# A change to a kernel

A Trainium2 kernel in raw Bass. Each change is traced through the code before it is run; then its result is given, and at the end why.

## The inputs

From the reference program:

~~~python
D_MODEL = 1024
BATCH = 1
SEQ = 256
DEPTH = 1
CHUNK = 64
MEM_LEN = 256
FOX_HEADS = 8
FOX_HEAD_DIM = 64
FOX_WIDTH = FOX_HEADS * FOX_HEAD_DIM
POOL_WIDTH = D_MODEL - FOX_WIDTH
POOL_WINDOWS = (2, 4, 8, 16)
POOL_GROUPS = len(POOL_WINDOWS)
POOL_GROUP_DIM = POOL_WIDTH // POOL_GROUPS
IN_COLS = 3 * FOX_WIDTH + POOL_WIDTH + FOX_HEADS
MEM_HEADS = 4
MEM_HEAD_DIM = 128
MEM_WIDTH = MEM_HEADS * MEM_HEAD_DIM
D_FF = ((-(-8 * D_MODEL // 3) + 255) // 256) * 256
Q_BLOCK = 128
EPS = 1e-6
SB_WIDTH = D_MODEL // 2
SB_HEAD_DIM = 64
SB_HEADS = SB_WIDTH // SB_HEAD_DIM
ML_WIDTH = D_MODEL - SB_WIDTH
ML_HEADS = 4
ML_HEAD_DIM = ML_WIDTH // ML_HEADS
MIX_WIDTH = SB_WIDTH + ML_WIDTH
CONV_WIDTH = 4
IN_SIZES = (SB_WIDTH, SB_WIDTH, SB_WIDTH, 2 * ML_WIDTH, ML_WIDTH, ML_WIDTH, ML_HEADS, ML_HEADS)
IN_WIDTH = 3 * SB_WIDTH + 4 * ML_WIDTH + 2 * ML_HEADS
PEER_HEADS = 8
PEER_NKEYS = 128
PEER_EXPERTS = PEER_NKEYS * PEER_NKEYS
PEER_TOPK = 16
PEER_QDIM = 256
N_MOD = 6
def setup_inputs(seed=0):
    out = dict(first_inputs(seed))
    for name, value in second_inputs(seed + 1).items():
        if name != "x":
            out[name + "_2"] = value
    return out
def setup_inputs(seed=0):
    import zlib
    import numpy as np
    out = dict(_drawn_inputs(seed))
    spreads = {}
    factors = {'g_q_fox': 3.58,
     'g_k_fox': 3.631,
     'g_mem_q': 6.003,
     'g_mem_kv': 4.35,
     'g_q_mem': 5.512,
     'g_k_mem': 5.226,
     'g_norm1_2': 6.336,
     'b_igate_2': 64.0,
     'g_q_sb_2': 8.0,
     'g_k_sb_2': 23.821,
     'g_out_sb_2': 47.427,
     'g_out_ml_2': 64.0,
     'g_norm2_2': 14.076}
    for name, (base, spread) in spreads.items():
        noise = np.random.default_rng([zlib.crc32(name.encode()), seed]).standard_normal(out[name].shape)
        drawn = base * np.exp(spread * noise) if base else spread * noise
        out[name] = __import__('jax').numpy.asarray(drawn.astype(out[name].dtype))
    for name, factor in factors.items():
        out[name] = (out[name] * factor).astype(out[name].dtype)
    return out
~~~

## The kernel

This version passes the check below. Parts that the changes do not touch are left out, as marked.

~~~python
import numpy as np
from contextlib import ExitStack
import concourse.bass as bass
from concourse import mybir
P = 128
S = 256
TB = S // P
D = 1024
KT = D // P
SLAB = 2048
FOX_H, FOX_D = 8, 64
FOX_A = FOX_D + 2
POOL_WINDOWS = (2, 4, 8, 16)
MEM_H, MEM_D = 4, 128
D_FF = 2816
FF_C = 256
FF_N = D_FF // FF_C
SB_H, SB_D = 8, 64
ML_H, ML_D = 4, 128
# ... lines 20 to 25 left out
EPS = 1e-6
# ... lines 27 to 29 left out
    row, col = i[:, None], i[None, :]
# ... lines 31 to 35 left out
    parts = {
        "ident": (row == col), "ones": np.ones((P, P)), "iota": np.broadcast_to(col, (P, P)),
        "fox_mask": np.where(col <= row, 0, -BIG),
        "ml_mask": np.where(row <= col, 0, -BIG),
        "sb_keep": (row < col),
        "sb_mask": np.where(row < col, 0, BIG),
# ... lines 42 to 48 left out
        self.eng, self.sem, self.n = eng, sem, 0
# ... lines 50 to 53 left out
    def after(self, n=None):
        n = self.n if n is None else n
        if n:
            self.eng.wait_ge(self.sem, n)
NSLOT = 4
OUT_ORDER = (1, 0), (1, 1), (0, 0), (0, 1)
def slab_order():
    order = [("w_mem_kv", j) for j in range(4)] + [("w_in", j) for j in range(8)]
# ... lines 62 to 72 left out
S_KV, S_IN, S_OUT, S_MQ, S_MO, S_FF, S_IN2, S_OUT2, S_PQ, S_EU, S_EV, S_END = (
# ... lines 74 to 78 left out
    return min(NSTEP, max(0, (s - GATE_FROM + 1) * 3 // 2))
# ... lines 80 to 88 stand in the diff
    "heads_copied": (("mem_kT_made", 2), ("fox_qT_made", 4), ("fox_kT_made", 4), ("mem_qT_made", 2),
# ... lines 90 to 119 left out
def program(nc, a, out):
    f32, f32r, bf16, u32 = mybir.dt.float32, mybir.dt.float32r, mybir.dt.bfloat16, mybir.dt.uint32
    ALU, ACT, AX = mybir.AluOpType, mybir.ActivationFunctionType, mybir.AxisListType
    PE, DVE, ACTE, POOL, SP = nc.tensor, nc.vector, nc.scalar, nc.gpsimd, nc.sync
    ctx = ExitStack()
    with ctx:
# ... lines 126 to 131 left out
        xh = sb("x_hi", [P, KT, S], f32r)
        xl = sb("x_lo", [P, KT, S], f32r)
# ... lines 134 to 139 left out
        ones = sb("ones", [P, P])
# ... lines 141 to 144 left out
        cols = sb("columns", [P, 256])
        stat = sb("statistics", [P, 64])
# ... lines 147 to 149 left out
        ps = ctx.enter_context(nc.psum_tensor("psum", [P, 8, 512], f32))
        made = {}
        def sem(name):
            name = SHARED.get(name, (name, 0))[0]
            if name not in made:
                made[name] = ctx.enter_context(nc.semaphore(name))
            return made[name]
        def after(name, n):
            return sem(name), SHARED.get(name, (name, 0))[1] + n
# ... lines 159 to 164 left out
        def slab_done(eng, n):
            eng.wait_ge(slab_used[n % NSLOT], n // NSLOT + 1)
# ... lines 167 to 175 left out
        def banks(b, n):
            return ps[:, b:b + n, :].rearrange("p b n -> p (b n)")
        def parts(slot, k, n):
            shape = dict(k=k, n=n)
            return tuple(t[:, slot, :].rearrange("p (k n) -> p k n", **shape) for t in (slab_hi, slab_lo))
        CM, CKV, CQ, CF = 0, 8, 16, 24
        C_FOXQ, C_FOXK, C_MEMQ, C_MEMK, C_PS = 32, 33, 34, 35, 36
        C_CT, C_SC, C_N1, C_N2, C_ADA, C_SBQ, C_SBK, C_CONV = 41, 49, 57, 65, 73, 121, 122, 124
        C_G1, C_G2, C_BG = 156, 164, 172
        A_MKT, A_MV, A_V, A_PIN, A_QT, A_KT, A_P, A_PT, A_MIX = 0, 1024, 2048, 3072, 4096, 6144, 8192, 12288, 15360
        gm = arena[:, 14336:16384].rearrange("p (b n) -> p b n", b=TB)
        NORM_AT = {MEM: 4096, MIX: 8192, MEMQ: 8192, FFN: 12288, MIX2: 7208, PEER: 8192}
        xs_of = lambda i: carve(NORM_AT[i], TB, D)
        full_of = lambda i: carve(NORM_AT[i] + TB * D, KT, S)
        norm_src = {MEM: gm, MIX: h, MEMQ: h, FFN: h, MIX2: h, PEER: h}
# ... lines 191 to 204 left out
        ada, ada_raw = carve(0, 3, SLAB), carve(6144, 3, SLAB)
        B_VSB, B_OML, B_VML, B_CV, B_PRE, B_QT, B_KT, B_QN, B_Y, B_ST = (
            0, 1024, 2048, 3088, 5136, 7208, 9256, 11304, 13352, 15400)
        COLS = S + P
# ... lines 209 to 229 left out
        g1, g1_diag, g1_y = carve(B_CV, D), carve(B_CV + 1024, KT, P), carve(B_QN, TB, D)
# ... lines 231 to 266 left out
            SP.dma_start(cols[:, 0:192], a["cols"]).then_inc(sem("columns_loaded"), 16)
            SP.dma_start(ident[:], a["ident"]).then_inc(sem("columns_loaded"), 16)
            SP.dma_start(ones[:], a["ones"]).then_inc(sem("columns_loaded"), 16)
# ... lines 270 to 347 left out
        def gpsimd_program():
# ... lines 349 to 355 stand in the diff
                POOL.wait_ge(*after("variance_made", k + 1))
                POOL.tensor_tensor(stat[:, at0:at0 + n], stat[:, at0:at0 + n], minus_half[:, 0:n],
                                   ALU.pow).then_inc(sem("rstd_made"), 1)
        def tensor_program():
            def mm(out, lhsT, rhs, start=True, stop=True):
                return PE.matmul(out, lhsT, rhs, start=start, stop=stop)
            def tr(out, in_):
                return PE.transpose(out, in_, ident[0:in_.shape[0], 0:in_.shape[0]])
            def mm3(out, ah, al, bh, bl, start, stop):
                mm(out, ah, bh, start, False)
                mm(out, ah, bl, False, False)
                return mm(out, al, bh, False, stop)
            def take(n):
                slot = n % NSLOT
                PE.wait_ge(hi_made[slot], n // NSLOT + 1)
                PE.wait_ge(lo_made[slot], n // NSLOT + 1)
# ... lines 372 to 411 stand in the diff
                                  bl[:, k % 4, col], xh[:, k, :], xl[:, k, :], k == 0, k == KT - 1)
                        if m == 3 and k == 3:
                            used(ins, n)
# ... lines 415 to 421 left out
            def head_transposes(name, of, n_heads, bank, n_rows):
                for b in range(n_heads // 2):
                    for j in range(2):
                        for tb in range(TB):
# ... lines 426 to 451 stand in the diff
            PE.wait_ge(*after("block1_constants_loaded", 48))
            mm(ps[:, 7, 16:24], upto, fl[:, 0, :])
            mm(ps[:, 7, 24:32], ones[:], fl[:, 0, :], True, False)
            mm(ps[:, 7, 24:32], upto, fl[:, 1, :], False, True).then_inc(sem("forget_sums_made"), 1)
# ... lines 456 to 505 left out
            PE.wait_ge(*after("pool_x_lo", 1))
# ... lines 507 to 516 stand in the diff
            for tb in range(TB):
# ... lines 518 to 529 left out
            for hh in range(MEM_H):
                o = ps[:, 4 + hh // 2, (hh % 2) * S:(hh % 2) * S + S]
                for mb in range(TB):
# ... lines 533 to 548 stand in the diff
                    for k in range(2):
                        for half in range(2):
                            cut = slice(half * 512, half * 512 + 512)
# ... lines 552 to 568 stand in the diff
                        ins = tr(ps[:, 6, k * S + tb * P:k * S + tb * P + P], hid[:, tb, k * P:k * P + P])
# ... lines 570 to 581 stand in the diff
            small_products().then_inc(sem("ml_gates_made"), 1)
# ... lines 583 to 676 left out
            PE.wait_ge(*after("gate1_diagonal_made", 1))
# ... lines 678 to 687 stand in the diff
                for m in range(4):
                    col = slice(m * P, m * P + P)
                    for k in range(4):
                        kk = 4 * half + k
# ... lines 692 to 695 left out
            def queries(c):
                if c >= 2:
# ... lines 698 to 704 stand in the diff
            for c in range(4):
# ... lines 706 to 770 left out
        def scalar_program():
            A = Chain(ACTE, sem("scalar_chain"))
            def hi(*numbers):
                for n in numbers:
                    slot = n % NSLOT
                    ACTE.wait_ge(raw_loaded[slot], 16 * (n // NSLOT + 1))
# ... lines 777 to 790 stand in the diff
                    ACTE.activation(dst[:, 2 * b:2 * b + 2, :],
                                    ps[0:n_rows, bank + b, :].rearrange("p (h n) -> p h n", h=2), ACT.Copy,
                                    scale=gain).then_inc(sem(name), 1)
# ... lines 794 to 799 left out
# ... lines 800 to 814 stand in the diff
            ACTE.activation(mksq, banks(4, 2).rearrange("p (h d) -> p h d", d=MEM_D), ACT.Square).then_inc(
                sem("mem_k_squared"), 1)
            slab_done(ACTE, S_KV + 3)
# ... lines 818 to 825 stand in the diff
# ... lines 826 to 850 left out
            for k, tb in enumerate((1, 0)):
# ... lines 852 to 854 left out
                for hh in range(FOX_H):
                    ACTE.activation(prob[:, tb, hh, 0:ns], sc[:, hh], ACT.Exp, bias=stat[:, at0 + hh:at0 + hh + 1],
                                    accum_out=stat[:, at0 + FOX_H + hh:at0 + FOX_H + hh + 1]).then_inc(
                        sem("fox_exp_made"), 1)
            for b in range(4):
                ACTE.wait_ge(*after("fox_weights_transposed", b + 1))
                ACTE.activation(pT0[:, 2 * b:2 * b + 2, :], ps[:, b, :].rearrange("p (h n) -> p h n", h=2),
                                ACT.Copy).then_inc(sem("fox_weightsT_copied"), 1)
# ... lines 863 to 872 stand in the diff
                sem("mem_q_squared"), 1)
            heads_out("mem_q_transposed", mqT, MEM_H, 2, P, cols[:, C_MEMQ:C_MEMQ + 1], "mem_qT_made")
            for tb in range(TB):
                at0 = 24 * tb
                sc = banks(4 + 2 * tb, 2).rearrange("p (h n) -> p h n", h=MEM_H)
                ACTE.wait_ge(*after("mem_max_made", tb + 1))
                for hh in range(MEM_H):
                    ACTE.activation(mprob[:, tb, hh], sc[:, hh], ACT.Exp, bias=stat[:, at0 + hh:at0 + hh + 1],
                                    accum_out=stat[:, at0 + MEM_H + hh:at0 + MEM_H + hh + 1]).then_inc(
                        sem("mem_exp_made"), 1)
            ACTE.wait_ge(*after("mem_weights_transposed", 3))
            ACTE.activation(mpT[:, 0], banks(0, 2).rearrange("p (h n) -> p h n", h=MEM_H), ACT.Copy).then_inc(
                sem("mem_pT_copied"), 1)
            ACTE.wait_ge(*after("moT_copied", 1))
# ... lines 887 to 899 stand in the diff
                n0 = S_FF + 2 + 3 * (c - 1) if c else S_FF
# ... lines 901 to 909 left out
                else:
                    hi(24)
# ... lines 912 to 926 stand in the diff
                ACTE.wait_ge(*after("conv_edge_set", 1))
                ACTE.activation(pre[:, 4 * c:4 * c + 4, CONV - 1:], banks(2 * c, 2).rearrange("p (k n) -> p k n", k=4),
                                ACT.Copy).then_inc(sem("conv_in_copied"), 1)
# ... lines 930 to 988 left out
            def mix_out(half, bank, done_before):
                for b in (0, 1):
                    ACTE.wait_ge(*after("mix_transposed", done_before + b + 1))
                    two = slice(4 * half + 2 * b, 4 * half + 2 * b + 2)
                    ACTE.activation(xh[:, two], ps[:, bank + b, :].rearrange("p (k n) -> p k n", k=2),
                                    ACT.Copy).then_inc(sem("mix_x_hi"), 1)
# ... lines 995 to 997 left out
# ... lines 998 to 1007 stand in the diff
                    ACTE.wait_ge(*after("keys_scored", c - 1))
                ACTE.activation(qT3[c % 2], banks(2 * (c % 2), 2).rearrange("p (k n) -> p k n", k=4),
                                ACT.Copy).then_inc(sem("query_copied"), 1)
# ... lines 1011 to 1074 left out
        def vector_program():
            V = Chain(DVE, sem("vector_chain"))
            rstds = iter(range(1, len(RSTD) + 1))
            def lo(*numbers):
                for n in numbers:
                    slot = n % NSLOT
                    DVE.wait_ge(hi_made[slot], n // NSLOT + 1)
                    DVE.tensor_tensor(slab_lo[:, slot, :], raw[:, slot, :], slab_hi[:, slot, :].bitcast(f32),
                                      ALU.subtract).then_inc(lo_made[slot], 1)
            def rstd():
                k = next(rstds)
                _, n, width, at0 = RSTD[k - 1]
# ... lines 1087 to 1127 stand in the diff
                DVE.tensor_reduce(st, scratch, AX.X, ALU.add).then_inc(sem(name + "_reduced"), 1)
                DVE.wait_ge(*after(name + "_reduced", 1))
# ... lines 1130 to 1154 stand in the diff
            DVE.wait_ge(*after("forget_products_made", 1))
            DVE.wait_ge(*after("block1_constants_loaded", 48))
            DVE.tensor_tensor(fl, ps[:, 7, 0:16].rearrange("p (b h) -> p b h", b=TB),
                              bfor.unsqueeze(1).to_broadcast([P, TB, FOX_H]), ALU.add).then_inc(sem("forget_added"), 1)
# ... lines 1159 to 1201 left out
            DVE.tensor_copy(foxT, banks(6, 2).rearrange("p (k n) -> p k n", k=4)).then_inc(sem("foxT_copied"), 1)
# ... lines 1203 to 1213 stand in the diff
                at0 = 24 * tb
# ... lines 1215 to 1218 left out
            for tb in range(TB):
                at0 = 24 * tb + MEM_H
# ... lines 1221 to 1227 left out
            DVE.tensor_copy(mpT[:, 1], banks(2, 2).rearrange("p (h n) -> p h n", h=MEM_H)).then_inc(
                sem("mem_pT_copied"), 1)
            DVE.wait_ge(*after("mem_mixed", 1))
# ... lines 1231 to 1239 stand in the diff
            V.after()
# ... lines 1241 to 1248 stand in the diff
            for c in range(FF_N):
                n0 = S_FF + 2 + 3 * (c - 1) if c else S_FF
# ... lines 1251 to 1263 left out
                if 1 <= c <= KT:
# ... lines 1265 to 1268 left out
                    for n in range(3):
                        DVE.wait_ge(*after(f"ada_loaded{n}", 16 * (k + 1)))
                        if k:
# ... lines 1272 to 1290 stand in the diff
            DVE.tensor_tensor(wsm_l[:], wsm2, wsm_h[:].bitcast(f32), ALU.subtract).then_inc(sem("ml_gate_weight_lo"), 1)
            lo(S_IN2 + 5, S_IN2 + 6)
# ... lines 1293 to 1408 left out
            def mix_low(half, bank, done_before):
                for b in (0, 1):
                    DVE.wait_ge(*after("mix_x_hi", done_before + b + 1))
                    two = slice(4 * half + 2 * b, 4 * half + 2 * b + 2)
                    DVE.tensor_tensor(xl[:, two], ps[:, bank + b, :].rearrange("p (k n) -> p k n", k=2),
                                      xh[:, two].bitcast(f32), ALU.subtract).then_inc(sem("mix_x_lo"), 1)
# ... lines 1415 to 1417 left out
            def gate_diagonal(m, dst):
                return DVE.tensor_tensor(
                    dst, ident[:].unsqueeze(1).to_broadcast([P, KT, P]),
                    cols[:, C_ADA + 8 * m:C_ADA + 8 * m + 8].unsqueeze(2).to_broadcast([P, KT, P]), ALU.mult)
# ... lines 1422 to 1432 stand in the diff
                halves = range(4 * c, 4 * c + 4)
                rows = [(scores[:, tb, m, :], tv[:, tb, m, :], ti[:, tb, m, :]) for tb in range(TB) for m in halves]
# ... lines 1435 to 1622 left out
    cols = np.zeros((P, 192), f4)
# ... lines 1624 to 1637 left out
    ada = w(i["w_ada_2"]).reshape(KT, P, 3, SLAB).transpose(0, 2, 1, 3)
# ... lines 1639 to 1670 left out
~~~

## The check

Each version is built for the chip and then run in the instruction-level simulator with its race detector on. The run must end, and the outputs must be finite and agree with the reference within bounds. A version can fail by a data race, a semaphore race, a deadlock, NaN or inf, wrong values, a read of memory that it has not written, or a refusal by the build. The simulator fills memory that was never written with NaN and refuses most reads of bytes that still belong to an earlier tile.

## Change 1, to the kernel above

~~~diff
--- before.py
+++ after.py
@@ -80,9 +80,11 @@
 def gates_end(block):
     return next(s for s in range(2 * EX_N) if gates_due(s) >= (block + 1) * (GATE_T // 8))
 MEM, MIX, MEMQ, FFN, MIX2, PEER = range(6)
-RSTD = [("n", 2, D, 0), ("n", 2, D, 2), ("h", 8, MEM_D, 8), ("h", 16, FOX_D, 8), ("h", 16, FOX_D, 24), ("n", 2, D, 0),
-        ("h", 8, MEM_D, 8), ("n", 2, D, 0), ("n", 2, D, 0), ("h", 16, SB_D, 8), ("h", 16, SB_D, 24), ("h", 8, ML_D, 8),
-        ("h", 4, SB_D, 8), ("h", 4, SB_D, 12), ("h", 4, SB_D, 8), ("h", 4, SB_D, 12), ("n", 2, D, 0)]
+RSTD = [("n", 1, D, 0), ("n", 1, D, 1), ("n", 1, D, 2), ("n", 1, D, 3), ("h", 8, MEM_D, 8), ("h", 16, FOX_D, 8),
+        ("h", 16, FOX_D, 24), ("n", 1, D, 0), ("n", 1, D, 1), ("h", 8, MEM_D, 8), ("n", 1, D, 0), ("n", 1, D, 1),
+        ("n", 1, D, 0), ("n", 1, D, 1), ("h", 16, SB_D, 8), ("h", 16, SB_D, 24), ("h", 8, ML_D, 8), ("h", 4, SB_D, 8),
+        ("h", 4, SB_D, 12), ("h", 4, SB_D, 8), ("h", 4, SB_D, 12), ("n", 1, D, 0), ("n", 1, D, 1)]
+ADA_CLEAR = 10
 IN_ORDER = {
     "heads_transposed": (("mem_k_transposed", 2), ("fox_q_transposed", 4), ("fox_k_transposed", 4),
                          ("mem_q_transposed", 2), ("sb_q_transposed", 4), ("sb_k_transposed", 4)),
@@ -349,7 +351,7 @@
             POOL.memset(minus_half[:], -0.5).then_inc(sem("half_set"), 1)
             POOL.wait_ge(*after("half_set", 1))
             for k, (_, n, _, at0) in enumerate(RSTD):
-                if k == 7:
+                if k == ADA_CLEAR:
                     POOL.wait_ge(*after("mem_x_lo", 1))
                     for n3 in range(3):
                         POOL.memset(ada[:, n3, :], 0.0).then_inc(sem("ada_cleared"), 1)
@@ -372,40 +374,47 @@
                 return slot
             def used(ins, n):
                 ins.then_inc(slab_used[n % NSLOT], 1)
-            def x_ready(norm, half):
-                PE.wait_ge(*after("x_hi_made", 4 * norm + 2 * half + 2))
-                PE.wait_ge(*after("x_lo_made", 4 * norm + 2 * half + 2))
-            def x_transposes(norm, bank):
-                PE.wait_ge(*after("x_scaled", 2 * norm + 2))
+            def x_ready(norm, tb, half):
+                PE.wait_ge(*after("x_hi_made", 4 * norm + 2 * tb + half + 1))
+                PE.wait_ge(*after("x_lo_made", 4 * norm + 2 * tb + half + 1))
+            def x_transposes(norm, bank, tb):
+                PE.wait_ge(*after("x_scaled", 2 * norm + tb + 1))
                 xs = xs_of(norm)
-                for b in range(4):
-                    for k in (2 * b, 2 * b + 1):
-                        for tb in range(TB):
-                            ins = tr(ps[:, bank + b, (k % 2) * S + tb * P:(k % 2) * S + tb * P + P],
-                                     xs[:, tb, k * P:k * P + P])
-                    ins.then_inc(sem("x_transposed"), 1)
-            def half_products(bank, n, half):
-                bh, bl = parts(n % NSLOT, 4, 512)
-                for tb in range(TB):
+                for half in range(2):
                     for k in range(4):
                         kk = 4 * half + k
-                        ins = mm3(ps[:, bank + tb, :], xh[:, kk, tb * P:tb * P + P], xl[:, kk, tb * P:tb * P + P],
-                                  bh[:, k], bl[:, k], half == 0 and k == 0, half == 1 and k == 3)
-                used(ins, n)
-            def gemm_chunk(bank, n, norm=None):
+                        ins = tr(ps[:, bank + 2 * tb + half, k * P:k * P + P], xs[:, tb, kk * P:kk * P + P])
+                    ins.then_inc(sem("x_transposed"), 1)
+            def half_products(bank, n, half, tb):
+                bh, bl = parts(n % NSLOT, 4, 512)
+                for k in range(4):
+                    kk = 4 * half + k
+                    ins = mm3(ps[:, bank + tb, :], xh[:, kk, tb * P:tb * P + P], xl[:, kk, tb * P:tb * P + P],
+                              bh[:, k], bl[:, k], half == 0 and k == 0, half == 1 and k == 3)
+                if tb == TB - 1:
+                    used(ins, n)
+            def gemm_chunk(bank, n):
                 for half in range(2):
-                    if norm is not None:
-                        x_ready(norm, half)
                     take(n + half)
-                    half_products(bank, n + half, half)
+                    for tb in range(TB):
+                        half_products(bank, n + half, half, tb)
+            def normed_chunk(bank, n, norm, rows_bank):
+                x_transposes(norm, rows_bank, 0)
+                for tb in range(TB):
+                    for half in range(2):
+                        if tb == 0 and half == 1:
+                            x_transposes(norm, rows_bank, 1)
+                        x_ready(norm, tb, half)
+                        take(n + half)
+                        half_products(bank, n + half, half, tb)
             def gemm_feat(bank, n, norm=None):
                 take(n)
                 take(n + 1)
                 pq = parts(n % NSLOT, 4, 512), parts((n + 1) % NSLOT, 4, 512)
                 for m in range(4):
                     for k in range(KT):
-                        if norm is not None and m == 0 and k % 4 == 0:
-                            x_ready(norm, k // 4)
+                        if norm is not None and m == 0 and k == 0:
+                            x_ready(norm, 1, 1)
                         bh, bl = pq[k // 4]
                         col = slice(m * P, m * P + P)
                         ins = mm3(ps[:, bank + m // 2, (m % 2) * S:(m % 2) * S + S], bh[:, k % 4, col],
@@ -426,26 +435,32 @@
                             o = j * S + tb * P
                             ins = tr(ps[0:n_rows, bank + b, o:o + P], of(2 * b + j, tb))
                     ins.then_inc(sem(name), 1)
-            def out_products(n, order):
+            def out_products(n, order, tbs=range(TB)):
                 half, c = order
                 take(n)
                 bh, bl = parts(n % NSLOT, 4, 512)
-                for tb in range(TB):
+                for tb in tbs:
                     for k in range(4):
                         kk = 4 * half + k
                         ins = mm3(ps[:, 2 * tb + c, :], xh[:, kk, tb * P:tb * P + P], xl[:, kk, tb * P:tb * P + P],
                                   bh[:, k], bl[:, k], half == 1 and k == 0, half == 0 and k == 3)
-                used(ins, n)
+                    if tb == TB - 1:
+                        used(ins, n)
+                return ins
+            def last_out_products(n0):
+                for tb in range(TB):
+                    for n in (2, 3):
+                        ins = out_products(n0 + n, OUT_ORDER[n], (tb,))
+                    if tb == 0:
+                        ins.then_inc(sem("first_rows_made"), 1)
             PE.wait_ge(*after("columns_loaded", 64))
-            x_transposes(MEM, 0)
-            gemm_chunk(4, S_KV, MEM)
+            normed_chunk(4, S_KV, MEM, 0)
             gemm_chunk(6, S_KV + 2)
             PE.wait_ge(*after("mem_k_normed", 1))
             head_transposes("mem_k_transposed", lambda hh, tb: mkn[:, tb * MEM_H + hh, :], MEM_H, 0, P)
             PE.wait_ge(*after("mem_kT_made", 2))
-            x_transposes(MIX, 0)
-            gemm_chunk(0, S_IN, MIX)
             PE.wait_ge(*after("mem_v_copied", 1))
+            normed_chunk(0, S_IN, MIX, 4)
             PE.wait_ge(*after("forget_weight_lo", 1))
             small_products().then_inc(sem("forget_products_made"), 1)
             PE.wait_ge(*after("forget_logs_made", 1))
@@ -507,10 +522,8 @@
             for n in range(2):
                 out_products(S_OUT + n, OUT_ORDER[n])
             PE.wait_ge(*after("fox_x_lo", 1))
-            for n in range(2, 4):
-                out_products(S_OUT + n, OUT_ORDER[n])
-            x_transposes(MEMQ, 4)
-            gemm_chunk(0, S_MQ, MEMQ)
+            last_out_products(S_OUT)
+            normed_chunk(0, S_MQ, MEMQ, 4)
             PE.wait_ge(*after("mem_q_normed", 1))
             head_transposes("mem_q_transposed", lambda hh, tb: mqn[:, tb * MEM_H + hh, :], MEM_H, 2, P)
             PE.wait_ge(*after("mem_qT_made", 2))
@@ -533,16 +546,22 @@
                     ins = mm(o, mv[:, mb, hh * MEM_D:hh * MEM_D + MEM_D], mpT[:, mb, hh, :], mb == 0, mb == 1)
             ins.then_inc(sem("mem_mixed"), 1)
             PE.wait_ge(*after("mem_x_lo", 1))
-            for c in range(2):
-                n = S_MO + c
-                take(n)
-                bh, bl = parts(n % NSLOT, 4, 512)
-                for tb in range(TB):
+            for tb in range(TB):
+                for c in range(2):
+                    n = S_MO + c
+                    take(n)
+                    bh, bl = parts(n % NSLOT, 4, 512)
                     for k in range(4):
                         ins = mm3(ps[:, 2 * tb + c, :], xh[:, k, tb * P:tb * P + P], xl[:, k, tb * P:tb * P + P],
                                   bh[:, k], bl[:, k], k == 0, k == 3)
-                used(ins, n)
-            def add_products(n, k0, begin, stop):
+                    if tb == TB - 1:
+                        used(ins, n)
+                if tb == 0:
+                    ins.then_inc(sem("first_rows_made"), 1)
+            def spread_ada(j):
+                return mm(ps[:, 7, 2 * j:2 * j + 2], ada[:, j // 16, (j % 16) * P:(j % 16) * P + P], ones[:, 0:2])
+            def add_products(n, k0, begin, stop, ada_tiles=()):
+                rest = list(ada_tiles)
                 take(n)
                 bh, bl = parts(n % NSLOT, 2, D)
                 for tb in range(TB):
@@ -552,17 +571,28 @@
                             ins = mm3(ps[:, 2 * tb + half, :], wh[:, k0 + k, tb * P:tb * P + P],
                                       wl[:, k0 + k, tb * P:tb * P + P], bh[:, k, cut], bl[:, k, cut],
                                       begin and k == 0, stop and k == 1)
+                            for j in rest[0:3]:
+                                spread = spread_ada(j)
+                            rest = rest[3:]
+                    if stop and tb == 0:
+                        ins.then_inc(sem("first_rows_made"), 1)
                 used(ins, n)
+                if ada_tiles:
+                    spread.then_inc(sem("ada_spread"), 1)
             hid = zs[:, 512:1024].rearrange("p (b n) -> p b n", b=TB)
-            x_transposes(FFN, 4)
             for c in range(FF_N):
                 n0 = S_FF + 2 + 3 * (c - 1) if c else S_FF
                 if c:
                     PE.wait_ge(*after("ff_hidden_made", c))
-                gemm_chunk(4, n0, None if c else FFN)
                 if c:
+                    gemm_chunk(4, n0)
                     PE.wait_ge(*after("ff_hidden_lo", c))
-                    add_products(n0 + 2, 0, c == 1, False)
+                    if c == FF_N - 1:
+                        for n in range(3):
+                            PE.wait_ge(*after(f"ada_summed{n}", KT))
+                    add_products(n0 + 2, 0, c == 1, False, range(24) if c == FF_N - 1 else ())
+                else:
+                    normed_chunk(4, n0, FFN, 4)
                 PE.wait_ge(*after("ff_hidden_made", c + 1))
                 for k in range(2):
                     for tb in range(TB):
@@ -570,12 +600,13 @@
                 ins.then_inc(sem("ff_hidden_transposed"), 1)
             PE.wait_ge(*after("ff_hidden_lo", FF_N))
             add_products(S_IN2 - 1, 0, False, True)
-            for n in range(3):
-                PE.wait_ge(*after(f"ada_summed{n}", KT))
-            for j in range(48):
-                ins = mm(ps[:, 4, 2 * j:2 * j + 2], ada[:, j // 16, (j % 16) * P:(j % 16) * P + P], ones[:, 0:2])
+            for j in range(24, 48):
+                ins = spread_ada(j)
+                if j == 35:
+                    x_transposes(MIX2, 4, 0)
             ins.then_inc(sem("ada_spread"), 1)
-            x_transposes(MIX2, 0)
+            PE.wait_ge(*after("ada_added", 2))
+            x_transposes(MIX2, 4, 1)
             gemm_feat(0, S_IN2, MIX2)
             gemm_feat(2, S_IN2 + 2)
             PE.wait_ge(*after("ml_gate_weight_lo", 1))
@@ -678,10 +709,13 @@
             for half in range(2):
                 ins = mm(ps[:, 4 + half, :], ones[:], carve(B_CV + 1024, TB, 512)[:, half, :])
             ins.then_inc(sem("gate1_spread"), 1)
+            PE.wait_ge(*after("mix_x_lo", 2))
+            for n in range(2):
+                out_products(S_OUT2 + n, OUT_ORDER[n])
             PE.wait_ge(*after("mix_x_lo", 4))
-            for n in range(4):
-                out_products(S_OUT2 + n, OUT_ORDER[n])
-            x_transposes(PEER, 0)
+            last_out_products(S_OUT2)
+            for tb in range(TB):
+                x_transposes(PEER, 4, tb)
             def feature_half(bank, n, half):
                 bh, bl = parts(n % NSLOT, 4, 512)
                 take(n)
@@ -698,7 +732,7 @@
                     PE.wait_ge(*after("query_copied", c - 1))
                 for half in range(2):
                     if c == 0:
-                        x_ready(PEER, half)
+                        x_ready(PEER, 1, half)
                     feature_half(2 * (c % 2), S_PQ + 2 * c + half, half)
             PE.wait_ge(*after("sub_keys_loaded", 16))
             queries(0)
@@ -777,14 +811,18 @@
                     if n >= NSLOT:
                         ACTE.wait_ge(slab_used[slot], n // NSLOT)
                     ACTE.activation(slab_hi[:, slot, :], raw[:, slot, :], ACT.Copy).then_inc(hi_made[slot], 1)
-            def norm_squares(norm, at0):
-                for tb in range(TB):
-                    ACTE.activation(xs_of(norm)[:, tb, :], norm_src[norm][:, tb, :], ACT.Square,
-                                    accum_out=stat[:, at0 + tb:at0 + tb + 1]).then_inc(sem("norm_squared"), 1)
-            def x_hi(norm, b):
-                ACTE.wait_ge(*after("x_full", 4 * norm + b + 1))
-                two = slice(2 * b, 2 * b + 2)
-                ACTE.activation(xh[:, two], full_of(norm)[:, two], ACT.Copy).then_inc(sem("x_hi_made"), 1)
+            def norm_squares(norm, at0, tb):
+                ACTE.activation(xs_of(norm)[:, tb, :], norm_src[norm][:, tb, :], ACT.Square,
+                                accum_out=stat[:, at0 + tb:at0 + tb + 1]).then_inc(sem("norm_squared"), 1)
+            def residual_squares(norm, at0, stage, tb):
+                ACTE.wait_ge(*after("residual_added", TB * stage + tb + 1))
+                norm_squares(norm, at0, tb)
+            def x_hi(norm, tb):
+                for half in range(2):
+                    ACTE.wait_ge(*after("x_full", 4 * norm + 2 * tb + half + 1))
+                    four, rows = slice(4 * half, 4 * half + 4), slice(tb * P, tb * P + P)
+                    ACTE.activation(xh[:, four, rows], full_of(norm)[:, four, rows], ACT.Copy).then_inc(
+                        sem("x_hi_made"), 1)
             def heads_out(transposed, dst, n_heads, bank, n_rows, gain, name):
                 for b in range(n_heads // 2):
                     ACTE.wait_ge(*after(transposed, b + 1))
@@ -800,15 +838,14 @@
             nc.scalar.preload_act_table_set("natural_log_exp_and_others")
             for tb in range(TB):
                 ACTE.wait_ge(*after(f"mem_loaded{tb}", 16))
-                ACTE.activation(xs_of(MEM)[:, tb, :], gm[:, tb, :], ACT.Square,
-                                accum_out=stat[:, tb:tb + 1]).then_inc(sem("norm_squared"), 1)
-            for b in range(3):
-                x_hi(MEM, b)
+                norm_squares(MEM, 0, tb)
+            x_hi(MEM, 0)
             hi(0)
-            x_hi(MEM, 3)
+            x_hi(MEM, 1)
             hi(1, 2, 3)
             ACTE.wait_ge(*after("x_loaded", 16))
-            norm_squares(MIX, 2)
+            for tb in range(TB):
+                norm_squares(MIX, 2, tb)
             hi(4, 5)
             slab_done(ACTE, S_KV + 1)
             ACTE.wait_ge(*after("x_lo_made", 4 * MEM + 4))
@@ -818,8 +855,8 @@
             ACTE.activation(mv, ps[:, 6:8, :], ACT.Copy).then_inc(sem("mem_v_copied"), 1)
             ACTE.wait_ge(*after("columns_loaded", 64))
             heads_out("mem_k_transposed", mkT, MEM_H, 0, P, cols[:, C_MEMK:C_MEMK + 1], "mem_kT_made")
-            for b in range(4):
-                x_hi(MIX, b)
+            for tb in range(TB):
+                x_hi(MIX, tb)
             ACTE.wait_ge(*after("forget_weight_loaded", 16))
             ACTE.activation(wsm_h[:], wsm, ACT.Copy).then_inc(sem("forget_weight_hi"), 1)
             hi(6, 7)
@@ -863,10 +900,10 @@
             ACTE.wait_ge(*after("foxT_copied", 1))
             ACTE.activation(xh[:, 0:4], foxT, ACT.Copy).then_inc(sem("fox_x_hi"), 1)
             hi(14, 15, 16, 17)
-            ACTE.wait_ge(*after("residual_added", TB))
-            norm_squares(MEMQ, 0)
-            for b in range(4):
-                x_hi(MEMQ, b)
+            for tb in range(TB):
+                residual_squares(MEMQ, 0, 0, tb)
+            for tb in range(TB):
+                x_hi(MEMQ, tb)
             hi(18, 19)
             slab_done(ACTE, S_MQ + 1)
             ACTE.activation(mqsq, banks(0, 2).rearrange("p (h d) -> p h d", d=MEM_D), ACT.Square).then_inc(
@@ -887,13 +924,11 @@
             ACTE.activation(xh[:, 0:4], moT, ACT.Copy).then_inc(sem("mem_x_hi"), 1)
             sil, cc = cols[:, C_SC:C_SC + 8], cols[:, C_CT:C_CT + 8]
             ACTE.activation(sil, cc, ACT.Exp, scale=-1.0).then_inc(sem("condition_exp_made"), 1)
-            ACTE.wait_ge(*after("residual_added", 2 * TB))
-            norm_squares(FFN, 0)
-            hi(20)
-            for b in range(3):
-                x_hi(FFN, b)
-            hi(21)
-            x_hi(FFN, 3)
+            hi(20, 21)
+            for tb in range(TB):
+                residual_squares(FFN, 0, 1, tb)
+            for tb in range(TB):
+                x_hi(FFN, tb)
             hi(22)
             sg = zs[:, 0:512].rearrange("p (b n) -> p b n", b=TB)
             for c in range(FF_N):
@@ -912,15 +947,14 @@
                 ACTE.wait_ge(*after("ff_hidden_transposed", c + 1))
                 ACTE.activation(wh[:, 0:2], ps[:, 6, :].rearrange("p (k n) -> p k n", k=2), ACT.Copy).then_inc(
                     sem("ff_hidden_hi"), 1)
-            ACTE.wait_ge(*after("residual_added", 3 * TB))
             for n in range(3):
                 ACTE.wait_ge(*after(f"ada_summed{n}", KT))
-            norm_squares(MIX2, 0)
+            for tb in range(TB):
+                residual_squares(MIX2, 0, 2, tb)
             hi(S_IN2 + 2)
-            for b in range(3):
-                x_hi(MIX2, b)
+            for tb in range(TB):
+                x_hi(MIX2, tb)
             hi(S_IN2 + 3)
-            x_hi(MIX2, 3)
             hi(S_IN2 + 4)
             for c in range(2):
                 slab_done(ACTE, S_IN2 + 2 * c + 1)
@@ -998,10 +1032,10 @@
             ACTE.wait_ge(*after("gate1_spread", 1))
             ACTE.activation(g1, banks(4, 2), ACT.Copy).then_inc(sem("gate1_made"), 1)
             hi(S_OUT2 + 2, S_OUT2 + 3, S_PQ, S_PQ + 1)
-            ACTE.wait_ge(*after("residual_added", 4 * TB))
-            norm_squares(PEER, 0)
-            for b in range(4):
-                x_hi(PEER, b)
+            for tb in range(TB):
+                residual_squares(PEER, 0, 3, tb)
+            for tb in range(TB):
+                x_hi(PEER, tb)
             def query_out(c):
                 slab_done(ACTE, S_PQ + 2 * c + 1)
                 if c >= 2:
@@ -1087,41 +1121,37 @@
                 DVE.tensor_scalar(stat[:, at0:at0 + n], stat[:, at0:at0 + n], 1.0 / width, EPS, ALU.mult,
                                   ALU.add).then_inc(sem("variance_made"), 1)
                 DVE.wait_ge(*after("rstd_made", k))
-            def x_scale(norm, at0, between=()):
-                DVE.wait_ge(*after("norm_squared", 2 * norm + 2))
-                k = next(rstds)
-                DVE.tensor_scalar(stat[:, at0:at0 + TB], stat[:, at0:at0 + TB], 1.0 / D, EPS, ALU.mult,
-                                  ALU.add).then_inc(sem("variance_made"), 1)
-                lo(*between)
+            def x_variance(norm, at0, tb):
+                DVE.wait_ge(*after("norm_squared", 2 * norm + tb + 1))
+                col = stat[:, at0 + tb:at0 + tb + 1]
+                DVE.tensor_scalar(col, col, 1.0 / D, EPS, ALU.mult, ALU.add).then_inc(sem("variance_made"), 1)
+                return next(rstds)
+            def x_scale(norm, at0, tb, k):
                 DVE.wait_ge(*after("rstd_made", k))
-                for tb in range(TB):
-                    DVE.tensor_scalar(xs_of(norm)[:, tb, :], norm_src[norm][:, tb, :], stat[:, at0 + tb:at0 + tb + 1],
-                                      None, ALU.mult).then_inc(sem("x_scaled"), 1)
-            def x_low(norm, b):
-                DVE.wait_ge(*after("x_hi_made", 4 * norm + b + 1))
-                two = slice(2 * b, 2 * b + 2)
-                DVE.tensor_tensor(xl[:, two], full_of(norm)[:, two], xh[:, two].bitcast(f32),
+                DVE.tensor_scalar(xs_of(norm)[:, tb, :], norm_src[norm][:, tb, :], stat[:, at0 + tb:at0 + tb + 1],
+                                  None, ALU.mult).then_inc(sem("x_scaled"), 1)
+            def x_low(norm, tb, half):
+                DVE.wait_ge(*after("x_hi_made", 4 * norm + 2 * tb + half + 1))
+                four, rows = slice(4 * half, 4 * half + 4), slice(tb * P, tb * P + P)
+                DVE.tensor_tensor(xl[:, four, rows], full_of(norm)[:, four, rows], xh[:, four, rows].bitcast(f32),
                                   ALU.subtract).then_inc(sem("x_lo_made"), 1)
-            def x_split(norm, bank, gain, shift=None, between=()):
-                full = full_of(norm)
-                for b in range(4):
-                    two = slice(2 * b, 2 * b + 2)
-                    gain_b = gain[:, two].unsqueeze(2).to_broadcast([P, 2, S])
-                    DVE.wait_ge(*after("x_transposed", 4 * norm + b + 1))
-                    src = ps[:, bank + b, :].rearrange("p (k n) -> p k n", k=2)
-                    if shift is None:
-                        DVE.tensor_tensor(full[:, two], src, gain_b, ALU.mult).then_inc(sem("x_full"), 1)
-                    else:
-                        V(DVE.tensor_tensor(full[:, two], src, gain_b, ALU.mult))
-                        V.after()
-                        DVE.tensor_tensor(full[:, two], full[:, two],
-                                          shift[:, two].unsqueeze(2).to_broadcast([P, 2, S]),
-                                          ALU.add).then_inc(sem("x_full"), 1)
-                    if b:
-                        x_low(norm, b - 1)
-                    if b == 2:
-                        lo(*between)
-                x_low(norm, 3)
+            def x_full(norm, bank, tb, half, gain, shift):
+                four, rows = slice(4 * half, 4 * half + 4), slice(tb * P, tb * P + P)
+                full = full_of(norm)[:, four, rows]
+                of = lambda c: c[:, four].unsqueeze(2).to_broadcast([P, 4, P])
+                DVE.wait_ge(*after("x_transposed", 4 * norm + 2 * tb + half + 1))
+                src = ps[:, bank + 2 * tb + half, :].rearrange("p (k n) -> p k n", k=4)
+                if shift is None:
+                    DVE.tensor_tensor(full, src, of(gain), ALU.mult).then_inc(sem("x_full"), 1)
+                else:
+                    V(DVE.tensor_tensor(full, src, of(gain), ALU.mult))
+                    V.after()
+                    DVE.tensor_tensor(full, full, of(shift), ALU.add).then_inc(sem("x_full"), 1)
+            def x_split(norm, bank, tb, gain, shift=None):
+                for half in range(2):
+                    x_full(norm, bank, tb, half, gain, shift)
+                for half in range(2):
+                    x_low(norm, tb, half)
             def head_norm(name, src, dst, n_heads, d, at0, scratch):
                 DVE.wait_ge(*after(name + "_squared", 1))
                 st = stat[:, at0:at0 + n_heads]
@@ -1130,25 +1160,46 @@
                 rstd()
                 DVE.tensor_tensor(dst, src, st.unsqueeze(2).to_broadcast([P, n_heads, d]),
                                   ALU.mult).then_inc(sem(name + "_normed"), 1)
-            def add_residual(gate=None, rows=None):
-                for tb in range(TB):
-                    y = banks(2 * tb, 2)
-                    if gate is not None:
-                        V(DVE.tensor_tensor(rows[:, tb], y, gate, ALU.mult))
-                        V.after()
-                        y = rows[:, tb]
-                    yield DVE.tensor_tensor(h[:, tb, :], h[:, tb, :], y, ALU.add)
-            x_scale(MEM, 0)
+            def add_residual(stage, last, tb, gate=None, rows=None):
+                if tb == 0:
+                    DVE.wait_ge(*after("first_rows_made", stage + 1))
+                else:
+                    slab_done(DVE, last)
+                y = banks(2 * tb, 2)
+                if gate is not None:
+                    V(DVE.tensor_tensor(rows[:, tb], y, gate, ALU.mult))
+                    V.after()
+                    y = rows[:, tb]
+                DVE.tensor_tensor(h[:, tb, :], h[:, tb, :], y, ALU.add).then_inc(sem("residual_added"), 1)
+            def residual_norm(stage, last, norm, bank, gain, shift=None, gate=None, rows=None):
+                add_residual(stage, last, 0, gate, rows)
+                k = x_variance(norm, 0, 0)
+                x_scale(norm, 0, 0, k)
+                add_residual(stage, last, 1, gate, rows)
+                x_full(norm, bank, 0, 0, gain, shift)
+                k = x_variance(norm, 0, 1)
+                x_full(norm, bank, 0, 1, gain, shift)
+                x_low(norm, 0, 0)
+                x_scale(norm, 0, 1, k)
+                x_low(norm, 0, 1)
+                x_split(norm, bank, 1, gain, shift)
+            for tb in range(TB):
+                x_scale(MEM, 0, tb, x_variance(MEM, 0, tb))
             DVE.wait_ge(*after("columns_loaded", 64))
-            x_split(MEM, 0, cols[:, CKV:CKV + 8], between=(0,))
+            x_split(MEM, 0, 0, cols[:, CKV:CKV + 8])
+            lo(0)
+            x_split(MEM, 0, 1, cols[:, CKV:CKV + 8])
             lo(1, 2, 3)
-            x_scale(MIX, 2)
+            k = [x_variance(MIX, 2, tb) for tb in range(TB)]
+            for tb in range(TB):
+                x_scale(MIX, 2, tb, k[tb])
             lo(4, 5)
             head_norm("mem_k", banks(4, 2).rearrange("p (h d) -> p h d", d=MEM_D), mkn, 8, MEM_D, 8, mksq)
             for col, parts_, d in ((C_MEMQ, P, MEM_D), (C_FOXQ, FOX_D, FOX_D), (C_SBQ, SB_D, SB_D)):
                 ins = DVE.tensor_scalar(cols[0:parts_, col:col + 1], cols[0:parts_, col:col + 1], d ** -0.5, None, ALU.mult)
             ins.then_inc(sem("query_gains_scaled"), 1)
-            x_split(MIX, 0, cols[:, CM:CM + 8])
+            for tb in range(TB):
+                x_split(MIX, 4, tb, cols[:, CM:CM + 8])
             DVE.wait_ge(*after("forget_weight_hi", 1))
             DVE.tensor_tensor(wsm_l[:], wsm, wsm_h[:].bitcast(f32), ALU.subtract).then_inc(sem("forget_weight_lo"), 1)
             lo(6, 7)
@@ -1203,11 +1254,7 @@
             DVE.wait_ge(*after("fox_x_hi", 1))
             DVE.tensor_tensor(xl[:, 0:4], foxT, xh[:, 0:4].bitcast(f32), ALU.subtract).then_inc(sem("fox_x_lo"), 1)
             lo(14, 15, 16, 17)
-            slab_done(DVE, S_OUT + 3)
-            for ins in add_residual():
-                ins.then_inc(sem("residual_added"), 1)
-            x_scale(MEMQ, 0)
-            x_split(MEMQ, 4, cols[:, CQ:CQ + 8])
+            residual_norm(0, S_OUT + 3, MEMQ, 4, cols[:, CQ:CQ + 8])
             lo(18, 19)
             head_norm("mem_q", banks(0, 2).rearrange("p (h d) -> p h d", d=MEM_D), mqn, 8, MEM_D, 8, mqsq)
             for tb in range(TB):
@@ -1231,9 +1278,7 @@
             DVE.tensor_copy(moT, banks(4, 2).rearrange("p (k n) -> p k n", k=4)).then_inc(sem("moT_copied"), 1)
             DVE.wait_ge(*after("mem_x_hi", 1))
             DVE.tensor_tensor(xl[:, 0:4], moT, xh[:, 0:4].bitcast(f32), ALU.subtract).then_inc(sem("mem_x_lo"), 1)
-            slab_done(DVE, S_MO + 1)
-            for ins in add_residual():
-                ins.then_inc(sem("residual_added"), 1)
+            lo(20, 21)
             sil, cc = cols[:, C_SC:C_SC + 8], cols[:, C_CT:C_CT + 8]
             DVE.wait_ge(*after("condition_exp_made", 1))
             V(DVE.tensor_scalar(sil, sil, 1.0, None, ALU.add))
@@ -1241,8 +1286,7 @@
             V(DVE.reciprocal(sil, sil))
             V.after()
             t_sil = V(DVE.tensor_tensor(sil, sil, cc, ALU.mult))
-            x_scale(FFN, 0, between=(20,))
-            x_split(FFN, 4, cols[:, CF:CF + 8], between=(21,))
+            residual_norm(1, S_MO + 1, FFN, 4, cols[:, CF:CF + 8])
             lo(22)
             sg = zs[:, 0:512].rearrange("p (b n) -> p b n", b=TB)
             hid = zs[:, 512:1024].rearrange("p (b n) -> p b n", b=TB)
@@ -1272,19 +1316,28 @@
                             DVE.wait_ge(*after(f"ada_summed{n}", k))
                         DVE.scalar_tensor_tensor(ada[:, n, :], ada_raw[:, n, :], cols[:, C_SC + k:C_SC + k + 1],
                                                  ada[:, n, :], ALU.mult, ALU.add).then_inc(sem(f"ada_summed{n}"), 1)
-            slab_done(DVE, S_IN2 - 1)
-            for ins in add_residual():
-                ins.then_inc(sem("residual_added"), 1)
-            md = cols[:, C_ADA:C_ADA + 48]
-            DVE.wait_ge(*after("ada_spread", 1))
-            V(DVE.tensor_tensor(md, md, ps[:, 4, 0:96].rearrange("p (j t) -> p j t", t=2)[:, :, 0], ALU.add))
+            def add_ada(part, c_out, c_g, m):
+                of = slice(24 * part, 24 * part + 24)
+                DVE.wait_ge(*after("ada_spread", part + 1))
+                md = cols[:, C_ADA:C_ADA + 48][:, of]
+                spread = ps[:, 7, 0:96].rearrange("p (j t) -> p j t", t=2)[:, of, 0]
+                DVE.tensor_tensor(md, md, spread, ALU.add).then_inc(sem("ada_added"), 1)
+                DVE.wait_ge(*after("ada_added", part + 1))
+                V(DVE.scalar_tensor_tensor(cols[:, c_out:c_out + 8], cols[:, C_ADA + 8 * m:C_ADA + 8 * m + 8], 1.0,
+                                           cols[:, c_g:c_g + 8], ALU.add, ALU.mult))
+            add_ada(0, C_G1, C_N1, 1)
+            gain, shift = cols[:, C_G1:C_G1 + 8], cols[:, C_ADA:C_ADA + 8]
+            add_residual(2, S_IN2 - 1, 0)
+            add_residual(2, S_IN2 - 1, 1)
+            k = [x_variance(MIX2, 0, tb) for tb in range(TB)]
+            for tb in range(TB):
+                x_scale(MIX2, 0, tb, k[tb])
+            lo(S_IN2 + 2)
+            add_ada(1, C_G2, C_N2, 4)
             V.after()
-            for c_out, c_g, m in ((C_G1, C_N1, 1), (C_G2, C_N2, 4)):
-                t_gain = V(DVE.scalar_tensor_tensor(cols[:, c_out:c_out + 8], cols[:, C_ADA + 8 * m:C_ADA + 8 * m + 8],
-                                                    1.0, cols[:, c_g:c_g + 8], ALU.add, ALU.mult))
-            x_scale(MIX2, 0, between=(S_IN2 + 2,))
-            V.after(t_gain)
-            x_split(MIX2, 0, cols[:, C_G1:C_G1 + 8], cols[:, C_ADA:C_ADA + 8], between=(S_IN2 + 3,))
+            for tb in range(TB):
+                x_split(MIX2, 4, tb, gain, shift)
+            lo(S_IN2 + 3)
             DVE.memset(pre[:, :, 0:CONV - 1], 0.0).then_inc(sem("conv_edge_set"), 1)
             lo(S_IN2 + 4)
             DVE.wait_ge(*after("ml_gate_weight_hi", 1))
@@ -1422,11 +1475,7 @@
             gate_diagonal(2, g1_diag).then_inc(sem("gate1_diagonal_made"), 1)
             lo(S_OUT2 + 2, S_OUT2 + 3, S_PQ, S_PQ + 1)
             DVE.wait_ge(*after("gate1_made", 1))
-            slab_done(DVE, S_OUT2 + 3)
-            for ins in add_residual(g1, g1_y):
-                ins.then_inc(sem("residual_added"), 1)
-            x_scale(PEER, 0)
-            x_split(PEER, 0, cols[:, C_G2:C_G2 + 8], cols[:, C_ADA + 24:C_ADA + 32])
+            residual_norm(3, S_OUT2 + 3, PEER, 4, cols[:, C_G2:C_G2 + 8], cols[:, C_ADA + 24:C_ADA + 32], g1, g1_y)
             NEG = -3.0e38
             slab = iter(range(S_PQ + 2, S_END))
             def choose(c):
~~~

### Trace

**1. The hunks in order.**
- `RSTD` splits each "n" entry into two one-column entries; `ADA_CLEAR = 10`.
- POOL clears `ada` at `k == ADA_CLEAR`.
- PE: `x_ready`, `x_transposes` work per row block, with PSUM bank `bank + 2*tb + half`; new `normed_chunk`.
- PE: `out_products` takes `tbs`; `last_out_products` increments `first_rows_made`. MIX transposes move to banks 4-7.
- PE memory output runs row block first.
- `add_products` interleaves `spread_ada` into bank 7; MIX2 transposes move to banks 4-7, with a wait on `ada_added`.
- PE second output: half 1 starts at `mix_x_lo` 2; PEER transposes go to banks 4-7.
- ACT: squares and `x_hi` per row block, `hi(20, 21)` earlier.
- DVE: `x_variance`, `x_scale`, `x_full`, `x_low`, `residual_norm`, `add_ada`.

**2. Do the rstd numbers match?** DVE draws MEM 1,2; MIX 3,4; mem_k 5; fox 6,7; MEMQ 8,9; mem_q 10; FFN 11,12; MIX2 13,14; six head norms 15-20 and one more, 21; PEER 22,23. The list has 23 entries in that order. Index 10 is FFN's first, where index 7 was before, so the `ada` clear keeps its place behind `mem_x_lo`. Matches.

**3. Counts per norm.** `x_transposed`, `x_full`, `x_hi_made` and `x_lo_made` each rise by 4 per norm, in order (tb,half) = (0,0),(0,1),(1,0),(1,1). For FFN (norm 3), `x_ready(3,0,0)` waits for 13 and `x_ready(3,1,1)` for 16. All four increments are issued in that order on one engine each. Consistent.

**4. Does MEM's `normed_chunk` block?** PE transposes tb 0, waits for `x_lo_made` 1, then slab 0. ACT does `x_hi(MEM, 0)`, then `hi(0)`; DVE does `x_split(..0..)`, then `lo(0)`. PE transposes tb 1 before `take(1)`, so `x_split(..1..)` can finish, and `lo(1, 2, 3)` follows. No cycle.

**5. MIX in banks 4-7.** Banks 4 and 5 held the memory keys; PE has waited for `mem_k_normed`. Banks 6 and 7 held values; `mem_v_copied` is now waited for before the transposes. Products into banks 0 and 1 follow `mem_kT_made` 2. Closed by those waits.

**6. Residual against running products (MEMQ).** At `first_rows_made` 1, PE has finished banks 0,1 and goes on in banks 2,3 with xh rows 128-255. DVE reads banks 0,1. Could ACT's `x_hi(MEMQ, 0)` overwrite xh rows still being read? It waits for `x_full`, which waits for `x_transposed`, incremented by PE instructions after every out product; the Trainium skill's TensorE page has matmuls completing in program order. The next product into bank 0 comes after `x_scaled`, which follows the residual read. `residual_added` tb 1 waits for `slab_done(DVE, last)`. Ordered.

**7. FFN with both banks at 4.** `normed_chunk(4, n0, FFN, 4)` transposes tb 0 into banks 4,5 and tb 1 into 6,7, while products go to bank 4 (tb 0) and 5 (tb 1). The first product follows `x_lo_made` 13; DVE issues `x_full(0,0)` and `x_full(0,1)` before `x_low(0,0)`. Bank 5's product follows `x_ready(norm, 1, 0)`. No overlap remains.

**8. Memory output and slabs.** Slabs are released when `tb == TB - 1`, c = 0 then 1. `hi(20, 21)` needs the S_MQ slabs in those slots released, and they have been. Fine.

**9. Spread counts.** `add_products` runs 2·2·2 = 8 inner trips with three tiles each: 24, j = 0..23, bank 7 columns 0-47. `spread.then_inc` gives `ada_spread` 1. Before that PE has waited for all `ada_summed` = KT. FFN's use of bank 7 ended before `x_lo_made` 16. Part 0 covers modulation columns 0-23, enough for m = 0 and 1; m = 4 lies in part 1. Values hold.

**10. Bank 7 between the two parts.** DVE runs

`DVE.wait_ge(*after("ada_spread", part + 1))` then `DVE.tensor_tensor(md, md, spread, ALU.add)` with `spread = ps[:, 7, 0:96]...`.

For part 0 this is a read of bank 7 columns 0-47, all partitions, after the FFN loop. What does PE wait for before it writes bank 7 again at j = 24? After `ada_spread` 1 it meets `ff_hidden_made` 11, `ff_hidden_lo` 11, `take(S_IN2-1)`, then `for j in range(24, 48): ins = spread_ada(j)`. The `ff_hidden` signals belong to the FFN loop, before `add_ada(0)` in DVE order. `take` waits on DVE's `lo_made`, but the prints after `add_ada(0)` show only `lo(S_IN2 + 2)` and later slabs, so slab S_IN2-1 was split before it. None follows the part 0 read.

The first wait that does is `x_transposes(MIX2, 4, 0)`, on `x_scaled` 9, and it stands after j = 35. `PE.wait_ge(*after("ada_added", 2))` comes after j = 47. So writes j = 24..35 go to bank 7 columns 48-71 with no order against DVE's read of columns 0-47. The bytes differ, but the bank and all quadrants are the same.

**11. Does disjointness save it?** The Trainium skill's PSUM page says TensorE writing and VectorE reading one bank × quadrant collide even at disjoint columns, and that guarding must be by bank, not address. The final `add_products` has 24 matmuls of 512 columns between, so the read probably comes earlier in time; that is duration, not a semaphore. The suspicion stands.

**12. MIX2 deadlock?** At j = 35 PE waits for `x_scaled` 9; DVE reaches it through `ada_spread` 1, `first_rows_made` 3, the slab release of S_IN2-1 and ACT's squares, all issued earlier. `add_ada(1)` then waits for `ada_spread` 2, after j = 47, with PE not held by it. PE then waits for `ada_added` 2. No cycle. Gains are followed by `V.after()`.

**13. Second output and PEER.** `mix_x_lo` 2 must cover half 1, and banks 0-3 must be free of the other half's copies; the calls giving half, bank and count are left out, so this is undecided. The PEER full area (10240-12287) overlaps `g1_y` tb 0 from 11304, but `x_full` waits on `x_transposed`, which depends on `residual_added`.

**14. Weighing.** Counts, norms, slabs and the wait graph agree. The fault found is bank 7: PE's second set of spreads against DVE's read of the first, unordered. It counts as a PSUM bank conflict if ordering is judged by semaphores, and could slip through if judged by simulated time. Forecast: a data race in that bank.

Verdict before the run: it fails with a data race (chance of passing: 36 in 100).

### Result

The version failed with a data race.

~~~text
PsumBankConflict: PSUM bank conflict (core 0): PE WRITE(psum) and the earlier DVE READ(psum) both use PSUM bank 7, partitions 0-31, and nothing orders them: the earlier instruction is DVE instruction #200 and engine PE is only synchronized with DVE instructions through #199.
Prior Instruction I-10198 : DVE TensorTensor wait:S[ada_spread]>=1 out=[dt.float32@columns_set+73:[[256, 128], [1, 24]]] in=[dt.float32@columns_set+73:[[256, 128], [1, 24]], dt.float32@psum_set+3584:[[4096, 128], [2, 24]]] op=AluOpType.add  update:S[ada_added]++1
Current Instruction I-1904 :  PE Matmult out=[dt.float32@psum_set+3632:[[4096, 128], [1, 2]]] in=[dt.float32@ones_set:[[128, 128], [1, 2]], dt.float32@arena_set+3072:[[16384, 128], [1, 128]]] start_tensor_calc=True stop_tensor_calc=True tile_size=(128, 128) tile_position=(0, 0) 
~~~

## Trying a fix

Steps 10 and 11 found this. `psum_set+3632` is 48 words past the read's 3584, so I-1904 is `spread_ada(24)`. The earlier read is the add of `add_ada(0)`, DVE #200. PE must wait for its `ada_added` before writing bank 7 again; disjoint columns do not help.

~~~diff
--- before.py
+++ after.py
@@ -601,4 +601,5 @@
             PE.wait_ge(*after("ff_hidden_lo", FF_N))
             add_products(S_IN2 - 1, 0, False, True)
+            PE.wait_ge(*after("ada_added", 1))
             for j in range(24, 48):
                 ins = spread_ada(j)
~~~

The wait orders spreads 24 to 47 after the first read of bank 7, and `ada_added` 2 already guards the second. No cycle arises: `add_ada(0)` needs `ada_spread` 1, issued earlier, and PE has by then finished the last `add_products`. The second increment of `ada_added` follows the new wait through `ada_spread` 2. What remains is a hidden second fault, most likely at the second output's banks 0-3 after `mix_x_lo` 2, where lines are left out. Chance of passing: 74 in 100.

The patched version passed the check.

The run confirms that one wait on `ada_added` 1 before j = 24 is enough for the check; the patched version was not run on a chip. It cures the fault, since the second batch is now ordered after the first read by a semaphore. All of the change's parts stay; given up is only the chance that spreads 24 to 35 run before or beside that read, since spreads 36 to 47 already came after it through `x_scaled` 9. The second fault feared at the second output did not show.

## Why change 1 failed

The fault is the one of steps 10 and 11: bank 7 is written again while nothing orders the write after the first read. The rule that decides it, by bank and quadrant and not by column, is in the message and in the Trainium skill's PSUM page.

The kernel before change 1 wrote all 48 products before one `ada_spread`, and read once, so no second batch could meet a read of the first.

The PSUM page says such a pair overlapping in time collides on a chip. Here `ada_spread` 1 fires before the last hidden transposes, and the 24 matmuls of 512 columns in the last `add_products` come before the second batch, so overlap is unlikely but nothing excludes it (not run).

The trace in hindsight. The forecast was right. Steps 10 and 11 decided it and hold. The result settles the doubt in step 14 whether the checker would judge by simulated time: it reported the pair although the read was the earlier one. Step 10 inferred the `lo` of slab S_IN2-1 from lines left out; the message agrees, since PE was synchronized only through #199. Step 13 left the second output undecided for left-out lines; the patched version keeps that code and passes.

To carry over. When one batch of PSUM writes with a single completion signal is split into two batches with a read between them, look for a semaphore order from the first read to the second batch's writes wherever they share a bank and a 32-partition quadrant, however disjoint the columns.
